# A change to a kernel

A Trainium2 kernel in raw Bass. Each change is traced through the code before it is run; then its result is given, and at the end why.

## The inputs

From the reference program:

~~~python
D_MODEL = 1024
BATCH = 1
SEQ = 512
DEPTH = 1
CHUNK = 64
Q_BLOCK = 128
EPS = 1e-6
DN_HEADS = 8
DN_DK = 128
DN_DV = 128
DN_CONV = 4
MLA_HEADS = 8
MLA_NOPE = 128
MLA_ROPE = 64
MLA_DV = 128
MLA_KV_RANK = 256
ROPE_THETA = 10000.0
D_FF = 2816
FFN_CONV = 3
DN_QK = DN_HEADS * DN_DK
DN_V = DN_HEADS * DN_DV
MLA_QD = MLA_HEADS * (MLA_NOPE + MLA_ROPE)
MLA_VD = MLA_HEADS * MLA_DV
IN_SPLITS = (DN_QK, DN_QK, DN_V, DN_V, DN_HEADS, DN_HEADS, MLA_QD, MLA_KV_RANK, MLA_ROPE, D_MODEL, D_MODEL)
D_IN = DN_QK * 2 + DN_V * 2 + DN_HEADS * 2 + MLA_QD + MLA_KV_RANK + MLA_ROPE + 2 * D_MODEL
HEAD_DIM = 64
RWKV_HEADS = 8
RWKV_WIDTH = RWKV_HEADS * HEAD_DIM
ATT_HEADS = 8
ATT_WIDTH = ATT_HEADS * HEAD_DIM
IDX_HEADS = 8
IDX_DIM = 64
DECAY_RANK = 64
AAA_RANK = 64
GATE_RANK = 128
MAX_TOPK = 256
D_FF_2 = ((8 * D_MODEL // 3 + 255) // 256) * 256
NORM_EPS = 1e-6
LNX_EPS = 64e-5
RWKV_COLS = 3 * RWKV_WIDTH + DECAY_RANK + AAA_RANK + GATE_RANK
ATT_COLS = 3 * ATT_WIDTH
def setup_inputs(seed=0):
    out = dict(first_inputs(seed))
    for name, value in second_inputs(seed + 1).items():
        if name != "x":
            out[name + "_2"] = value
    return out
def setup_inputs(seed=0):
    import zlib
    import numpy as np
    out = dict(_drawn_inputs(seed))
    spreads = {}
    factors = {'norm1_w': 7.674,
     'dn_norm_w': 8.0,
     'mla_kv_norm_w': 8.0,
     'mla_w_uk': 2.77,
     'mla_q_norm_w': 8.0,
     'mla_k_norm_w': 8.0,
     'norm2_w': 18.355,
     'ffn_conv_b': 25.565,
     'w_decay_up_2': 70.848,
     'k_k_2': 200.0,
     'k_a_2': 12.707,
     'lnx_g_2': 200.0,
     'lnx_b_2': 200.0,
     'norm1_g_2': 5.786,
     'w0_2': 26.568,
     'r_k_2': 6.86,
     'w_o_att_2': 23.841,
     'norm2_g_2': 64.0}
    for name, (base, spread) in spreads.items():
        noise = np.random.default_rng([zlib.crc32(name.encode()), seed]).standard_normal(out[name].shape)
        drawn = base * np.exp(spread * noise) if base else spread * noise
        out[name] = __import__('jax').numpy.asarray(drawn.astype(out[name].dtype))
    for name, factor in factors.items():
        out[name] = (out[name] * factor).astype(out[name].dtype)
    return out
~~~

## The kernel

This version passes the check below. Parts that the changes do not touch are left out, as marked.

~~~python
from contextlib import ExitStack
from itertools import chain
import numpy as np
import concourse.bass as bass
from concourse import mybir
F32 = mybir.dt.float32
F32R = mybir.dt.float32r
I32 = mybir.dt.int32
ALU = mybir.AluOpType
ACT = mybir.ActivationFunctionType
AX_X = mybir.AxisListType.X
P = 128
S = 512
D = 1024
KD = D // P
NT = S // P
H = 8
# ... lines 18 to 25 left out
LNX_EPS = 64e-5
NEG = -1e30
LOW = -3e38
# ... lines 29 to 36 stand in the diff
        self.bank_of, self.use_of, self.last = {}, {}, {}
        self.turns, self.uses = {}, [0] * 8
        self.steps, self.open = 0, []
        self.panels, self.release = {}, []
    def begin(self, key, banks):
        n = self.turns.get(banks, 0)
        self.turns[banks] = n + 1
        b = banks[n % len(banks)]
        self.bank_of[key], self.use_of[key] = b, self.uses[b]
        self.uses[b] += 1
        self.open.append(key)
    def end(self, key, part):
        if key is None:
            key = self.open.pop()
        elif key in self.open:
            self.open.remove(key)
        self.steps += 1
        self.last[key] = self.steps
        if part is not None:
            self.last[key + (part,)] = self.steps
    def panel(self, stage, i):
        if (stage, i) not in self.panels:
            self.panels[stage, i] = len(self.panels)
            self.release.append(0)
        return self.panels[stage, i]
class Counting:
    def wait_ge(self, *wanted):
        pass
    def then_inc(self, *told):
        pass
# ... lines 67 to 71 left out
def constants():
# ... lines 73 to 101 left out
    col = inv_mla[np.arange(P) % 32][:, None].astype(np.float32)
# ... lines 103 to 125 left out
def build(nc, a):
# ... lines 127 to 132 left out
    with ExitStack() as ctx:
# ... lines 134 to 136 left out
        def sem(name):
            if name not in sems:
                sems[name] = ctx.enter_context(nc.semaphore(name))
            return sems[name]
        with nc.sbuf_tensor("xT", [P, KD, S], F32) as xT:
# ... lines 142 to 146 left out
        with nc.sbuf_tensor("ar", [P, 50, S], F32) as ar:
# ... lines 148 to 151 left out
        trig = sb("trig", [P, 2, S])
        cols = sb("cols", [P, NCOLS])
        modT = sb("modT", [P, 48])
        amp = sb("amp", [P, 2, KD])
# ... lines 156 to 158 left out
        sm4 = sb("sm4", [P, 12, NT, 16])
        st = sb("st", [P, 64])
# ... lines 161 to 163 left out
        def col(name, i=0, n=1):
            return cols[:, COL_AT[name] + i:COL_AT[name] + i + n]
        def const(name):
            return cm[:, CONST_128.index(name), :]
        pe_done = sem("pe_done")
# ... lines 169 to 175 stand in the diff
            return ps[:, bank(name, i), :]
        split_before = {}
        def ahead(eng, name, i=0):
            if eng in split_before:
                split_before[eng](last[name, i])
        def filled(eng, name, i=0):
            ahead(eng, name, i)
            eng.wait_ge(pe_done, last[name, i])
        def read(name, i=0):
            return bank_read[bank(name, i)], use(name, i) + 1
        def emptied(eng, name, i=0):
            ahead(eng, name, i)
            eng.wait_ge(*read(name, i))
        def linker(eng, chain):
            n = [0]
            def link(ins, s=None, value=None):
                if s is None:
                    n[0] += 1
                    s, value = chain, n[0]
                ins.then_inc(s, 1)
                eng.wait_ge(s, value)
            return link
        def tile(i):
            return ar[:, i, :]
# ... lines 200 to 203 left out
        def h_mix(k):
# ... lines 205 to 219 left out
        AQ, AK, QI, KI, AV, SEL, SCO, WORK, REL, OA, MERGE = 4, 8, 12, 16, 18, 22, 25, 28, (29, 17), 35, 42
        OM_MU, OM_KA, EC, WI, TOP8 = 0, 14, 24, 56, 88
        QN, QR, KN, KR, MV, CKV, KROPE, KRW = 24, 32, 36, 44, 0, 8, 10, 11
# ... lines 223 to 228 left out
        CKV_HIGH, Y_HIGH, MERGE_HIGH = [12, 13], list(range(30, 34)), list(range(12, 20))
# ... lines 230 to 236 left out
        AB_X, AB_A, AB_E, AB_B, G, GC, EGC, KDEC, BE, BETA, AB_R = range(11)
        def tok(which, t, lo=0, n=8):
# ... lines 239 to 247 left out
        def tensor_program(pe, te, counting):
            mm, turn = te.matmul, te.transpose
            def begin(name, i=0, banks=ALL_BANKS):
                if counting:
                    jobs.begin((name, i), banks)
                if use(name, i):
                    pe.wait_ge(bank_read[bank(name, i)], use(name, i))
            def end(ins, job=None, part=None):
                if counting:
                    jobs.end(job, part)
                ins.then_inc(pe_done, 1)
# ... lines 259 to 269 left out
            def project(stage, src, jobs, ready=None, kt=KD, per=2, i0=0):
                for i in range(i0, i0 + jobs):
                    w = panel(stage, i // per, PANEL // kt)
                    begin(stage, i)
                    for k in range(kt):
                        if ready and i == 0:
                            pe.wait_ge(*ready(k))
                        ins = product(pst(stage, i), [x[:, k, (i % per) * P:(i % per + 1) * P] for x in w], src(k), k == 0, k == kt - 1)
                    end(ins)
                    done_with(stage, i // per)
# ... lines 280 to 303 left out
            def column_sums(name, i, squares, waits=(), sel="ones"):
# ... lines 305 to 348 left out
            def attention(name, units, score, value, smt, ptt, dense=None):
                n = len(units)
                banks = CHAIN_BANKS if dense else ALL_BANKS
                for u in range(n + 3):
# ... lines 353 to 358 left out
                    if 2 <= u < n + 2:
# ... lines 360 to 362 left out
                        for kt in range(qt + 1):
                            ins = turn(pst((name, "turn", u - 2))[:, kt * P:(kt + 1) * P],
                                                      tile(smt[(u - 2) % 4])[:, kt * P:(kt + 1) * P], const("ident"))
# ... lines 366 to 376 left out
            def feed_forward(sfx, norm):
                project("up" + sfx, h_ff, 44, lambda k: norm_step("low", norm, k))
                for p in range(4):
                    jobs = (2 * p, 2 * p + 1)
                    for s in range(3):
# ... lines 382 to 385 left out
                        for m, i in enumerate(jobs):
# ... lines 387 to 389 left out
                                kk = 8 * s + k
                                g = (tileR(G_HIGH + kk), tileR(G_LOW + kk)) if kk < NG else (hH[:, kk - NG, :], tileR(G_REST + kk - NG))
                                ins = product(pst("down" + sfx, i), [x[:, k, m * P:(m + 1) * P] for x in w], g, kk == 0, kk == NF - 1)
# ... lines 393 to 423 stand in the diff
                    if m == 9:
# ... lines 425 to 431 stand in the diff
                    mm(pst("gc")[:, t * 16:t * 16 + 8], const("utri"), tok(G, t), start=True, stop=True)
                    ins = mm(pst("gc")[:, t * 16 + 8:t * 16 + 16], const("ones"), tok(G, t), start=True, stop=True)
                end(ins)
                def gdn_job(what, t, hf):
                    c = slice(t * P, (t + 1) * P)
                    begin((what, t, hf))
                    for h in range(hf * HALF, (hf + 1) * HALF):
# ... lines 439 to 441 left out
                        else:
                            ins = turn(out, tile((K0 if what == "kt" else V0) + h)[:, c], const("ident"))
                    end(ins)
                for t in range(NT):
                    c = slice(t * P, (t + 1) * P)
                    for hf in range(2):
                        hs = range(hf * HALF, (hf + 1) * HALF)
                        begin(("gb", t, hf))
                        for h in hs:
                            ins = mm(heads4(("gb", t, hf))[:, h % HALF, :], tok(G, t, h, 1).to_broadcast([P, P]), const("utri"),
# ... lines 452 to 455 left out
                        for h in hs:
                            ins = mm(heads4(("bb", t, hf))[:, h % HALF, :], tok(BETA, t, h, 1).to_broadcast([P, P]), const("ident"),
# ... lines 458 to 464 left out
                    for hf in range(2):
                        begin(("ks", t, hf))
                        if t:
                            pe.wait_ge(sem("gdn_state"), 2 * t + hf + 1)
                        else:
                            pe.wait_ge(sem("gdn_state"), hf + 1)
# ... lines 471 to 491 left out
                    for hf in range(2):
                        begin(("su", t, hf))
                        for h in range(hf * HALF, (hf + 1) * HALF):
                            ins = mm(heads4(("su", t, hf))[:, h % HALF, :], heads(KD_ROW, h), heads(VN, h), start=True, stop=True)
                        end(ins)
                for h in range(H):
# ... lines 498 to 510 stand in the diff
                for h in range(H):
                    begin("uk", h)
                    for k in range(2):
# ... lines 514 to 519 stand in the diff
                                sel=[const("low64" if h % 2 else "top64"), const("ones")])
                w = panel("ukv", 1, D)
                for i in range(8):
# ... lines 523 to 528 left out
                for p in range(4):
                    pe.wait_ge(sem("qr_w"), p + 1)
                    begin("qrot", p)
                    end(mm(pst("qrot", p), const("rot"), tile(QR + p), start=True, stop=True))
                for h in range(H):
                    column_sums("kss", h, [tile(8), tile((14, 49)[h % 2])], [(sem("kr_sq"), 1), (sem("nope_sq"), H + h + 1)],
                                sel=[const("top64"), const("ones")])
                emptied(pe, "mv", 7)
                def score(out, h, qt):
                    if qt == 0:
                        pe.wait_ge(sem("k_scaled"), h + 1)
                    b = slice(64 * (h % 2), 64 * (h % 2) + 64)
# ... lines 541 to 543 left out
                def value(out, h, kt):
                    return out[:, 0:P], ar[:, MV + 2 * kt + h // 4, (h % 4) * P:(h % 4 + 1) * P]
                project("gate_dn0", h_mix, 2)
                attention("mla", UNITS, score, value, (12, 13, 14, 11), (15, 48),
                          chain(woven("gate_dn0", h_mix, 2, 2), woven("gate_mla0", h_mix, 4), woven("gate_dn1", h_mix, 2)))
# ... lines 549 to 561 left out
            def block_2():
# ... lines 563 to 670 left out
                    end(mm(pst("index", i)[:, 0:(qt + 1) * P], head64(tile(QI + h // 2), h)[:, qt * P:(qt + 1) * P],
                           head64(tile(KI), h)[:, 0:(qt + 1) * P], start=True, stop=True))
# ... lines 673 to 682 left out
                for i in range(8):
                    emptied(pe, "aq", i)
                    begin("arot", i)
                    end(mm(pst("arot", i), const("rot"), tile(AQ + i), start=True, stop=True))
                project("gate_a", h_mix, 8)
                project("yr", parts_in(Y_HIGH, range(RHO, RHO + 4)), 8, lambda k: part_ready("low", "y_rw", k), kt=4, per=4)
# ... lines 689 to 695 left out
                attention("dsa", UNITS, score, value, (30, 31, 32, 29), (33, 34), woven("gate_b", h_mix, 8))
                project("ya", parts_in(OA_HIGH, range(OA, OA + 4)), 8, lambda k: part_ready("low", "o_dsa", k), kt=4, per=4)
                project("wout", parts_in(MERGE_HIGH, range(MERGE, MERGE + 8)), 8, lambda k: part_ready("low", "merged", k))
# ... lines 699 to 707 left out
        block = ctx.enter_context(nc.Block())
        @block.sync
        def _(sp):
# ... lines 711 to 727 stand in the diff
                sp.dma_start(raw[:, n % RAW, :], a["panels"][PANEL_AT[stage] + i]).then_inc(panel_in[n % RAW], 16)
                if n == 1:
# ... lines 730 to 737 stand in the diff
                if (stage, i) == ("rkv", 1):
                    for i in range(KD):
                        emptied(sp, "down", i)
                    sp.dma_start(a["out"], xT[:]).then_inc(sem("x_kept"), 16)
                    sp.wait_ge(pe_done, last["rms3", 0])
                    sp.dma_start(lora[:], a["lora"]).then_inc(small2_in, 16)
                    sp.dma_start(wix[:], a["wix"]).then_inc(small2_in, 16)
                    sp.dma_start(trig[:], a["trig"]).then_inc(trig_in, 16)
                if (stage, i) == ("wout", 0):
                    sp.wait_ge(sem("x_kept"), 16)
                    sp.wait_ge(pe_done, last["gate_b", 7])
                    sp.dma_start(xT[:], a["out"]).then_inc(sem("x3_in"), 16)
            for i in range(0, KD, 2):
                sp.wait_ge(sem("y_out"), i + 2)
                sp.dma_start(a["out"][:, i:i + 2, :], xT[:, i:i + 2, :]).then_inc(out_sent, 16)
            sp.wait_ge(out_sent, 16 * (KD // 2))
# ... lines 754 to 757 left out
        def _(act):
# ... lines 759 to 823 left out
            def attention(name, units, scale, smt, ptt, out, between=None):
                n = len(units)
                for u in range(n + 3):
                    if u < n:
# ... lines 828 to 831 left out
                        link(af(tile(smt[u % 4])[:, 0:w], tile(smt[u % 4])[:, 0:w], ACT.Exp, bias=st[:, u % 4:u % 4 + 1],
                                scale=scale, accum_out=st[:, 4 + u % 4:5 + u % 4]), sem(f"{name}_exp"), u + 1)
                    if 2 <= u < n + 2:
# ... lines 835 to 839 left out
                        link(nc.scalar.copy(tile(ptt[(u - 2) % 2])[:, 0:w], pst((name, "turn", u - 2))[:, 0:w]), *read((name, "turn", u - 2)))
                    if u >= 3:
                        h, qt = units[u - 3]
                        filled(act, (name, "values", u - 3))
                        dst, src = out(h, qt, pst((name, "values", u - 3)))
                        link(nc.scalar.copy(dst, src), *read((name, "values", u - 3)))
# ... lines 846 to 852 left out
                    for i in (2 * p, 2 * p + 1):
                        high_gated(sfx, i)
                high_rest(sfx)
# ... lines 856 to 865 stand in the diff
                act.wait_ge(ab_in, 16)
                high(narrow[:, 0, :], wab[:].rearrange("p k c -> p (k c)"), sem("narrow_high"), 1)
                for i in range(24):
# ... lines 869 to 871 left out
                    if i == 19:
                        filled(act, "ab")
                        link(nc.scalar.copy(tile(V0 + 7)[0:16, :], pst("ab")[0:16, :]), *read("ab"))
                    if i in (7, 11, 15, 19):
                        rstds("l2", range(i - 7, i - 3), (28, 29, 30, 31), 1.0, sem("l2_rstd"), sem("qk_normed"),
                              power_bias=(col("qscale") if i < 15 else 0.0))
                act.wait_ge(sem("ab_dve"), 1)
                link(af(sm4[:, AB_E, :, 0:8], sm4[:, AB_A, :, 0:8], ACT.Exp, scale=-1.0))
                link(af(sm4[:, AB_R, 0, 8:16], col("a_log", 0, 8), ACT.Exp))
                link(af(sm4[:, AB_B, :, 0:8], sm4[:, AB_B, :, 0:8], ACT.Exp, scale=-1.0))
                link(af(sm4[:, AB_E, :, 8:16], sm4[:, AB_E, :, 0:8], ACT.Ln, bias=col("one")), sem("ab_act"), 1)
# ... lines 883 to 885 left out
                for t in range(NT):
# ... lines 887 to 893 left out
                    for hf in range(2):
                        filled(act, ("vn", t, hf))
                        link(nc.scalar.copy(pair(VN, hf), heads4(("vn", t, hf))), *read(("vn", t, hf)))
                    for hf in range(2):
                        filled(act, ("ot", t, hf))
                        link(nc.scalar.copy(ar[:, V0 + hf * HALF:V0 + (hf + 1) * HALF, t * P:(t + 1) * P],
                                            heads4(("ot", t, hf))), *read(("ot", t, hf)))
                for g in range(2):
                    rstds("onorm", range(4 * g, 4 * g + 4), (28, 29, 30, 31), 1.0 / P, sem("o_rstd"), sem("o_scaled"))
                for h in range(H):
                    filled(act, "z", h)
                    link(af(tile(Q0 + h), pst("z", h), ACT.Silu), *read("z", h))
                for i in range(3):
                    filled(act, "mkv", i)
                    link(nc.scalar.copy(tile(CKV + i), pst("mkv", i)), *read("mkv", i))
                for i in range(2):
                    link(af(tile(12 + i), tile(CKV + i), ACT.Square), sem("kv_sq"), i + 1)
                for i in range(12):
                    filled(act, "mq", i)
                    if i == 0:
                        act.wait_ge(sem("o_scaled"), 8)
                    link(nc.scalar.copy(tile(QN + i), pst("mq", i)), *read("mq", i))
# ... lines 916 to 922 stand in the diff
                            high(tileR(CKV_HIGH[k]), tile(CKV + k), *part_ready("high", "ckv", k))
                for p in range(4):
                    link(af(tile(MV + p), tile(QR + p), ACT.Square), sem("qr_sq"), p + 1)
                for h in range(H):
                    filled(act, "uk", h)
                    link(nc.scalar.copy(tile(KN + h), pst("uk", h)), *read("uk", h))
# ... lines 929 to 931 left out
                for i in range(8):
                    filled(act, "mv", i)
                    link(nc.scalar.copy(tile(MV + i), pst("mv", i)), *read("mv", i))
                link(af(tile(8), tile(KROPE), ACT.Square), sem("kr_sq"), 1)
# ... lines 936 to 941 left out
                def mla_between(u):
# ... lines 943 to 945 left out
                    if u % 4 == 0 and u >= 4:
                        name, m = WOVEN_GATES[u // 4 - 1]
                        filled(act, name, m)
                        link(nc.scalar.copy(tile(GATE[name][m]), pst(name, m)), *read(name, m))
                attention("mla", UNITS, 192 ** -0.5, (12, 13, 14, 11), (15, 48),
                          lambda h, qt, src: (tile(QN + h)[:, qt * P:(qt + 1) * P], src[:, 0:P]), mla_between)
                for j, (name, m) in enumerate(WOVEN_GATES):
# ... lines 953 to 974 left out
            def block_2():
# ... lines 976 to 981 left out
                for i in range(14):
                    emptied(act, *(("rkv", i) if i < 12 else ("wag", i - 12)))
                    if 4 <= i < 8:
                        link(af(tile(36 + i), tile(i), ACT.Square, scale=col("k_k", i - 4)), sem("kk_sq"), i - 3)
# ... lines 986 to 996 left out
                for p in range(4):
                    link(af(tile(36 + p), tile(36 + p), ACT.Exp, scale=-0.5, bias=col("ln1024")), sem("kk_rstd"), p + 1)
# ... lines 999 to 1041 left out
                    link(af(tile(REL[i % 2])[:, 0:w], pst("index", i)[:, 0:w], ACT.Relu), *read("index", i))
# ... lines 1043 to 1093 left out
        def _(dve):
            link = linker(dve, sem("dve_chain"))
            v = nc.vector
            tt, ts, stt = v.tensor_tensor, v.tensor_scalar, v.scalar_tensor_tensor
# ... lines 1098 to 1102 left out
            def lows(name, high_tiles, base):
                for k, t in enumerate(high_tiles):
                    low_part(name, k, t, base)
# ... lines 1106 to 1130 left out
            def inverse(name, t, levels, between, job):
                am, xtr, xx, mk, p1 = BASES[name]
                for hf in range(2):
                    dve.wait_ge(sem(f"{name}_masked0"), 2 * t + hf + 1)
                    link(tt(pair(xtr, hf), bm(const("ident")), pair(mk, hf), ALU.subtract), sem(f"{name}_xt0"), 2 * t + hf + 1)
# ... lines 1136 to 1145 left out
            def attention(name, units, scale, smt, bias, between=None):
                n = len(units)
                for u in range(n + 1):
                    if u < n:
# ... lines 1150 to 1157 left out
                        link(ts(st[:, u % 4:u % 4 + 1], st[:, 8 + u % 4:9 + u % 4], -scale, None, ALU.mult), sem(f"{name}_peak"), u + 1)
                    if u >= 1:
# ... lines 1160 to 1162 left out
                        r = st[:, 12 + (u - 1) % 4:13 + (u - 1) % 4]
                        link(v.reciprocal(r, st[:, 4 + (u - 1) % 4:5 + (u - 1) % 4]))
                        link(ts(tile(smt[(u - 1) % 4])[:, 0:w], tile(smt[(u - 1) % 4])[:, 0:w], r, None, ALU.mult), sem(f"{name}_probs"), u)
# ... lines 1166 to 1180 left out
            def tell(s, value):
                link(v.memset(st[:, 63:64], 0.0), s, value)
            def rope(dst, src, job, i, tmp):
                filled(dve, job, i)
                link(tt(tmp, pst(job, i), trig[:, 1, :], ALU.mult), *read(job, i))
                link(tt(dst, src, trig[:, 0, :], ALU.mult))
                link(tt(dst, dst, tmp, ALU.add))
            def block_1():
# ... lines 1189 to 1210 stand in the diff
                normed("rms1", tile(24), lambda i: amp[:, 0, i:i + 1], lambda i: modT[:, i:i + 1], lambda i: xL[:, i, :])
                dve.wait_ge(sem("narrow_high"), 1)
                link(low(narrow[:, 1, :], wab[:].rearrange("p k c -> p (k c)"), narrow[:, 0, :]), sem("narrow"), 1)
# ... lines 1214 to 1217 left out
                for m in range(12):
                    if m == 11:
                        filled(dve, "ab_turn")
                        ab = pst("ab_turn")[:, 0:64].rearrange("p (t c) -> p t c", c=16)
                        link(tt(sm4[:, AB_X, :, 0:8], ab[:, :, 0:8], bm(col("dt_bias", 0, 8), NT), ALU.add))
                        link(v.tensor_copy(sm4[:, AB_B, :, 0:8], ab[:, :, 8:16]), *read("ab_turn"))
                        link(ts(sm4[:, AB_A, :, 0:8], sm4[:, AB_X, :, 0:8], -1.0, None, ALU.mult))
                        link(tt(sm4[:, AB_A, :, 0:8], sm4[:, AB_X, :, 0:8], sm4[:, AB_A, :, 0:8], ALU.max), sem("ab_dve"), 1)
# ... lines 1226 to 1241 stand in the diff
                link(ts(sm4[:, AB_B, :, 0:8], sm4[:, AB_B, :, 0:8], 1.0, None, ALU.add))
                link(v.reciprocal(sm4[:, BETA, :, 0:8], sm4[:, AB_B, :, 0:8]), sem("beta_ready"), 1)
                filled(dve, "gc")
# ... lines 1245 to 1248 left out
                for hf in range(2):
                    link(v.memset(pair(ST, hf), 0.0), sem("gdn_state"), hf + 1)
                def gdn_job(what, t, hf):
                    h0 = hf * HALF
                    filled(dve, (what, t, hf))
                    dst, factor = {"kq": (ATT, pair(DT, hf)), "kt": (KD_ROW, bh(tok(KDEC, t, h0, 4))), "vt": (VB, bh(tok(BETA, t, h0, 4)))}[what]
                    link(tt(pair(dst, hf), heads4((what, t, hf)), factor, ALU.mult), *read((what, t, hf)))
                for t in range(NT):
                    for hf in range(2):
# ... lines 1258 to 1260 left out
                        link(tt(pair(DT, hf), pair(DT, hf), bm(const("neg_after")), ALU.add), sem("gb_masked"), n)
# ... lines 1262 to 1271 left out
                    for hf in range(2):
                        filled(dve, ("su", t, hf))
                        link(tt(pair(ST, hf), pair(ST, hf), bh(tok(EGC, t, 8 + hf * HALF, 4)), ALU.mult))
                        link(tt(pair(ST, hf), pair(ST, hf), heads4(("su", t, hf)), ALU.add), *read(("su", t, hf)))
                        tell(sem("gdn_state"), 2 * t + hf + 3)
# ... lines 1277 to 1308 stand in the diff
                    b = slice(64 * (h % 2), 64 * (h % 2) + 64)
                    link(stt(tile(QN + h), tile(QN + h), col("qn_nope"), rs, ALU.mult, ALU.mult))
                    link(stt(tile(QR + h // 2)[b, :], tile(QR + h // 2)[b, :], col("qn_rope")[b, :], rs[b, :], ALU.mult, ALU.mult),
                         sem("q_scaled"), h + 1)
                    if h % 2:
                        link(v.memset(st[:, 62:63], 0.0), sem("qr_w"), h // 2 + 1)
                for p in range(4):
                    rope(tile(QR + p), tile(QR + p), "qrot", p, tile(46 + p % 2))
                for h in range(H):
                    dve.wait_ge(sem("k_rstd"), h + 1)
                    rs = tile(RS_K[h % 4])
                    b = slice(64 * (h % 2), 64 * (h % 2) + 64)
                    link(stt(tile(KN + h), tile(KN + h), col("kn_nope"), rs, ALU.mult, ALU.mult))
                    link(tt(tile(KR + h // 2)[b, :], tile(KRW)[b, :], rs[b, :], ALU.mult), sem("k_scaled"), h + 1)
# ... lines 1323 to 1327 left out
                lows("o_mla", O_MLA_HIGH, QN)
                def gate(name, m):
                    if (name, m) in WOVEN_GATES:
                        dve.wait_ge(sem("gate_ready"), WOVEN_GATES.index((name, m)) + 1)
# ... lines 1332 to 1334 left out
                for fb in range(2):
# ... lines 1336 to 1340 left out
                    for m in range(4):
# ... lines 1342 to 1344 left out
                        link(tt(tile(MIX + 4 * fb + m), tile(MIX + 4 * fb + m), g, ALU.add), sem("mix"), 4 * fb + m + 1)
# ... lines 1346 to 1360 left out
            def block_2():
                link(ts(sm2[:, OM_MU:OM_MU + 14], col("mu", 0, 14), -1.0, 1.0, ALU.mult, ALU.add))
                link(ts(sm2[:, OM_KA:OM_KA + 4], col("k_a", 0, 4), -1.0, 1.0, ALU.mult, ALU.add))
                normed("rms3", tile(39), lambda i: col("norm1_2", i), None, lambda i: xL[:, i, :], (sem("x_kept"), 16))
# ... lines 1365 to 1378 left out
                for p in range(4):
# ... lines 1380 to 1382 left out
                    link(ts(tmp, tile(BT + p), col("k_a", p), sm2[:, OM_KA + p:OM_KA + p + 1], ALU.mult, ALU.add), sem("a_read"), p + 1)
                    link(tt(tile(KT + p), tile(KT + p), tmp, ALU.mult))
                    link(stt(tmp, tile(RHO + p), col("r_k", p), tile(KT + p), ALU.mult, ALU.mult), sem("bonus_in"), p + 1)
# ... lines 1386 to 1395 left out
                def rw_job(what, t, par):
                    if what in ("rn", "rb", "rk"):
                        dst, mask = {"rn": (NTR, "strict64"), "rb": (BRT, "incl64"), "rk": (KRT, "incl64")}[what]
# ... lines 1399 to 1437 left out
                for n, i in enumerate((4, 0, 1, 2, 3)):
                    rope(tile(QI + i), tile(QI + i), "irot", i, tile(39))
                    link(v.memset(st[:, 62:63], 0.0), sem("index_qk"), n + 1)
                for i in range(24):
                    q, h = i // 8, i % 8
                    w = (q + 2) * P
                    acc, wt = tile(SCO + q)[:, 0:w], sm2[:, WI + 8 * (q + 1) + h:WI + 8 * (q + 1) + h + 1]
                    emptied(dve, "index", i)
                    if h == 0:
                        link(ts(acc, tile(REL[i % 2])[:, 0:w], wt, None, ALU.mult), sem("index_used"), i + 1)
                    else:
                        link(stt(acc, tile(REL[i % 2])[:, 0:w], wt, acc, ALU.mult, ALU.add), sem("index_used"), i + 1)
                for q in range(3):
                    w = (q + 2) * P
                    acc, work, sel = (tile(i)[:, 0:w] for i in (SCO + q, WORK, SEL + q))
# ... lines 1453 to 1462 left out
                link(v.memset(st[:, 62:63], 0.0), sem("dsa_qk"), 1)
# ... lines 1464 to 1474 left out
                for m in range(8):
# ... lines 1476 to 1478 left out
                    link(tt(tile(MERGE + m), tile(MERGE + m), tile(GB[m]), ALU.add), sem("merged"), m + 1)
# ... lines 1480 to 1495 left out
                for i in range(KD):
                    link(stt(xT[:, i, :], xT[:, i, :], col("normf", i), tile(9), ALU.mult, ALU.mult), sem("y_out"), i + 1)
# ... lines 1498 to 1500 left out
        def _(pool):
# ... lines 1502 to 1504 left out
            lows = [0]
# ... lines 1506 to 1604 left out
TURN = [201.0 / 32.0]
# ... lines 1606 to 1608 left out
PI_IN = float(np.nextafter(np.float32(np.pi), np.float32(0)))
# ... lines 1610 to 1643 left out
def lay_out(i):
# ... lines 1645 to 1652 left out
    q, k, v, z, al, be, mq, ckv, kr, gd, gm = (w_in[:, at[j]:at[j + 1]] for j in range(11))
# ... lines 1654 to 1664 left out
    mq = mq.reshape(D, H, 192)
    nope, rope = mq[:, :, :128].reshape(D, 1024), mq[:, :, 128:].reshape(D, 512)
# ... lines 1667 to 1692 left out
~~~

## The check

Each version is built for the chip and then run in the instruction-level simulator with its race detector on. The run must end, and the outputs must be finite and agree with the reference within bounds. A version can fail by a data race, a semaphore race, a deadlock, NaN or inf, wrong values, a read of memory that it has not written, or a refusal by the build. The simulator fills memory that was never written with NaN and refuses most reads of bytes that still belong to an earlier tile.

## Change 1, to the kernel above

~~~diff
--- before.py
+++ after.py
@@ -29,8 +29,7 @@
 PANEL = 2048
 RAW = 2
 SPLIT = 2
-ADA_BASE = (8, 16, 34, 42)
-ADA_AFTER = (0, 1, 3, 4, 6, 7, 9, 10)
+ADA_BASE = (8, 16, 34, 42, 8, 32, 40, 32, 40, 32, 40, 32)
 L2_AFTER = {4: 0, 6: 1, 8: 2, 10: 3}
 class Jobs:
     def __init__(self):
@@ -169,7 +168,7 @@
         bank_read = [sem(f"bank{b}_read") for b in range(8)]
         panel_in = [sem(f"panel_in{s}") for s in range(RAW)]
         panel_high, panel_low = sem("panel_high"), sem("panel_low")
-        ada_in = [sem(f"ada_in{b}") for b in range(4)]
+        ada_in = [sem(f"ada_in{i}") for i in range(12)]
         cols_in, consts_in, x_in, small2_in, ab_in, pos_in, trig_in, out_sent = (
             sem(n) for n in ("cols_in", "consts_in", "x_in", "small2_in", "ab_in", "pos_in", "trig_in", "out_sent"))
         def pst(name, i=0):
@@ -393,31 +392,40 @@
                             end(ins, ("down" + sfx, i), s)
                         done_with("down" + sfx, 3 * p + s)
             def block_1():
-                def ada(i):
-                    if i == 0:
-                        pe.wait_ge(ada_in[0], 16)
-                    else:
-                        pe.wait_ge(sem("ada_used"), i)
+                def ada_rows(i):
+                    pe.wait_ge(ada_in[i], 16)
+                    begin("ada_rows", i)
+                    for k in range(KD):
+                        q = slice(32 * (k % 4), 32 * (k % 4) + 32)
+                        ins = mm(pst("ada_rows", i)[q, :], st[:, k:k + 1].to_broadcast([P, 32]), tile(ADA_BASE[i] + k), start=(k < 4), stop=(k >= 4))
+                    end(ins)
+                def ada_columns(i):
+                    emptied(pe, "ada_rows", i)
                     begin("ada", i)
                     for m in range(4):
-                        out, c = pst("ada", i)[:, m:m + 1], slice(m * P, (m + 1) * P)
-                        if i == 0:
-                            for k in range(KD):
-                                ins = mm(out, tile(ADA_BASE[0] + k)[:, c], st[:, k:k + 1], start=(k == 0), stop=(k == KD - 1))
-                        else:
-                            ins = mm(out, tile(32 + i % 2)[:, c], const("ones")[:, 0:1], start=True, stop=True)
+                        ins = mm(pst("ada", i)[:, m:m + 1], tile(29 + i)[:, m * P:(m + 1) * P], st[:, 61:62], start=True, stop=True)
+                    end(ins)
+                def ada(i):
+                    pe.wait_ge(sem("ada_used"), i - 3)
+                    begin("ada", i)
+                    for m in range(4):
+                        ins = mm(pst("ada", i)[:, m:m + 1], tile(48 + i % 2)[:, m * P:(m + 1) * P], const("ones")[:, 0:1], start=True, stop=True)
                     end(ins)
                 pe.wait_ge(sem("silu_c"), 1)
-                ada(0)
+                ada_rows(0)
+                ada_rows(1)
+                pe.wait_ge(sem("one_in_32"), 1)
+                ada_columns(0)
+                ada_columns(1)
+                ada_rows(2)
                 pe.wait_ge(consts_in, 16)
                 column_sums("rms1", 0, [tile(i) for i in (0, 6, 7)],
                             [norm_step("added", "rms1"), norm_step("squares", "rms1", 6), norm_step("squares", "rms1", 7)])
-                for i in range(1, 4):
-                    ada(i)
+                ada_columns(2)
+                ada_rows(3)
+                ada_columns(3)
                 for m in range(12):
                     project("qkv", h_mix, 2, lambda k: norm_step("low", "rms1", k), i0=2 * m)
-                    if m - 2 in ADA_AFTER:
-                        ada(4 + ADA_AFTER.index(m - 2))
                     if m in L2_AFTER:
                         for i in range(4 * L2_AFTER[m], 4 * L2_AFTER[m] + 4):
                             column_sums("l2", i, [tile(24 + i % 4)], [(sem("l2_sq"), i + 1)])
@@ -425,7 +433,6 @@
                         narrow_product("ab", 16, 1)
                     if m == 10:
                         narrow_turn("ab", tile(V0 + 7), 16)
-                ada(11)
                 pe.wait_ge(sem("g_ready"), 1)
                 begin("gc")
                 for t in range(NT):
@@ -498,13 +505,22 @@
                     column_sums("onorm", h, [tile(24 + h % 4)], [(sem("onorm_sq"), h + 1)])
                 project("z", h_mix, 8)
                 project("mkv", h_mix, 3)
+                ada(4)
+                ada(5)
                 project("mq", h_mix, 4)
+                ada(6)
                 column_sums("kvn", 0, [tile(12), tile(13)], [(sem("kv_sq"), i + 1) for i in range(2)])
-                project("mq", h_mix, 4, i0=4)
+                project("mq", h_mix, 2, i0=4)
+                ada(7)
+                project("mq", h_mix, 2, i0=6)
+                ada(8)
                 pe.wait_ge(sem("kr_w"), 1)
                 begin("krot")
                 end(mm(pst("krot"), const("rot"), tile(KRW), start=True, stop=True))
-                project("mq", h_mix, 4, i0=8)
+                project("mq", h_mix, 2, i0=8)
+                ada(9)
+                project("mq", h_mix, 2, i0=10)
+                ada(10)
                 w = panel("ukv", 0, D)
                 latent = parts_in(CKV_HIGH, [CKV, CKV + 1])
                 pe.wait_ge(*part_ready("low", "ckv", 1))
@@ -514,6 +530,7 @@
                         ins = product(pst("uk", h), [x[:, k, h * P:(h + 1) * P] for x in w], latent(k), k == 0, k == 1)
                     end(ins)
                 done_with("ukv", 0)
+                ada(11)
                 for h in range(H):
                     column_sums("qss", h, [tile(MV + h // 2), tile(MV + 4 + h % 4)],
                                 [(sem("qr_sq"), h // 2 + 1), (sem("nope_sq"), h + 1)],
@@ -711,17 +728,14 @@
             sp.dma_start(cols[:], a["cols"]).then_inc(cols_in, 16)
             sp.dma_start(cT[:], a["cT"]).then_inc(cols_in, 16)
             def load_ada(i):
-                if i >= 4:
-                    sp.wait_ge(sem("ada_used"), i - 2)
-                b = i if i < 4 else 2 + i % 2
-                sp.dma_start(ar[:, ADA_BASE[b]:ADA_BASE[b] + 8, :], a["ada"][i]).then_inc(ada_in[b], 16)
+                sp.dma_start(ar[:, ADA_BASE[i]:ADA_BASE[i] + 8, :], a["ada"][i]).then_inc(ada_in[i], 16)
             load_ada(0)
             load_ada(1)
             sp.dma_start(xT[:], a["xT"]).then_inc(x_in, 16)
             sp.dma_start(cm[:], a["cm"]).then_inc(consts_in, 16)
             load_ada(2)
             load_ada(3)
-            ada_loads = {1: 4, 2: 5, **{m + 3: 6 + j for j, m in enumerate(ADA_AFTER[:6])}}
+            ada_after = {("mkv", 1): 7, ("mq", 0): 8, ("mq", 1): 9, ("mq", 2): 10, ("mq", 4): 11}
             for (stage, i), n in panels.items():
                 if n >= RAW:
                     sp.wait_ge(panel_low, n - RAW + 1)
@@ -730,8 +744,16 @@
                     sp.dma_start(wab[:], a["wab"]).then_inc(ab_in, 16)
                     sp.dma_start(wide[:], a["wide"]).then_inc(sem("wide_in"), 16)
                     sp.dma_start(trig[:, 0, :].bitcast(I32), a["posb"]).then_inc(pos_in, 16)
-                if n in ada_loads:
-                    load_ada(ada_loads[n])
+                if (stage, i) == ("z", 3):
+                    for hf in range(2):
+                        filled(sp, ("su", NT - 1, hf))
+                    sp.wait_ge(sem("gdn_state"), 2 * NT + 2)
+                    load_ada(4)
+                    load_ada(5)
+                    load_ada(6)
+                if (stage, i) in ada_after:
+                    sp.wait_ge(sem("ada_used"), ada_after[stage, i] - 5)
+                    load_ada(ada_after[stage, i])
                 if (stage, i) == ("wo", 0):
                     sp.wait_ge(pe_done, last["gate_mla1", 3])
                     sp.dma_start(xT[:], a["xT"]).then_inc(x_in, 16)
@@ -856,10 +878,17 @@
             def block_1():
                 act.wait_ge(cols_in, 32)
                 link(af(st[:, 0:8], cT[:], ACT.Silu), sem("silu_c"), 1)
+                def ada_row(i):
+                    filled(act, "ada_rows", i)
+                    link(nc.scalar.copy(tile(29 + i), pst("ada_rows", i)), *read("ada_rows", i))
+                ada_row(0)
+                ada_row(1)
                 act.wait_ge(x_in, 16)
                 squares("rms1", 0)
+                ada_row(2)
                 logarithm_next()
                 rstd("rms1", 0, tile(24), tile(24), 1.0 / D, *norm_step("rstd", "rms1"))
+                ada_row(3)
                 split_before[act] = split
                 split(0)
                 high_input("rms1", lambda i: modT[:, i:i + 1])
@@ -916,7 +945,7 @@
                     if i == 3:
                         act.wait_ge(sem("angle"), 2)
                         for k in range(2):
-                            link(af(trig[:, k, :], tile(42 - k), ACT.Sin), sem("trig"), k + 1)
+                            link(af(trig[:, k, :], tile(30 - k), ACT.Sin), sem("trig"), k + 1)
                         rstd("kvn", 0, tile(14), tile(15), 1.0 / RANK, sem("kv_rstd"), 1)
                         for k in range(2):
                             act.wait_ge(sem("ckv"), k + 1)
@@ -1189,22 +1218,23 @@
                 dve.wait_ge(cols_in, 32)
                 dve.wait_ge(sem("silu_c"), 1)
                 def ada_products(i):
-                    b = i if i < 4 else 2 + i % 2
-                    dve.wait_ge(ada_in[b], 16 if i < 4 else 16 * (i // 2))
-                    if i >= 3:
+                    dve.wait_ge(ada_in[i], 16)
+                    if i >= 6:
                         filled(dve, "ada", i - 2)
-                    acc = tile(32 + i % 2)
-                    link(ts(acc, tile(ADA_BASE[b]), st[:, 0:1], None, ALU.mult))
+                    acc = tile(48 + i % 2)
+                    link(ts(acc, tile(ADA_BASE[i]), st[:, 0:1], None, ALU.mult))
                     for k in range(1, KD):
-                        ins = stt(acc, tile(ADA_BASE[b] + k), st[:, k:k + 1], acc, ALU.mult, ALU.add)
+                        ins = stt(acc, tile(ADA_BASE[i] + k), st[:, k:k + 1], acc, ALU.mult, ALU.add)
                         if k < KD - 1:
                             link(ins)
-                    link(ins, sem("ada_used"), i)
+                    link(ins, sem("ada_used"), i - 3)
                 def ada_out(i):
                     filled(dve, "ada", i)
                     link(tt(modT[:, 4 * i:4 * i + 4], pst("ada", i)[:, 0:4], col("b_ada", 4 * i, 4), ALU.add), *read("ada", i))
-                for i in range(1, 4):
-                    ada_products(i)
+                link(v.memset(st[:, 61:62], 0.0))
+                for q in range(3):
+                    link(v.memset(st[32 * q:32 * q + 1, 61:62], 1.0))
+                link(v.memset(st[96:97, 61:62], 1.0), sem("one_in_32"), 1)
                 for i in range(4):
                     ada_out(i)
                 link(stt(amp[:, 0, :], modT[:, 8:16], 1.0, col("norm1", 0, 8), ALU.add, ALU.mult))
@@ -1226,16 +1256,9 @@
                     for i in (2 * m, 2 * m + 1):
                         filled(dve, "qkv", i)
                         causal_conv("qkv", i, tile(Q0 + i), [col("conv", 4 * i + j) for j in range(4)], None, None)
-                    if m in ADA_AFTER:
-                        ada_products(4 + ADA_AFTER.index(m))
-                    if m - 3 in ADA_AFTER:
-                        ada_out(4 + ADA_AFTER.index(m - 3))
                     if m - 2 in L2_AFTER:
                         unit_heads(L2_AFTER[m - 2])
                 unit_heads(3)
-                ada_out(10)
-                ada_out(11)
-                link(stt(amp[:, 1, :], modT[:, 32:40], 1.0, col("norm2", 0, 8), ALU.add, ALU.mult))
                 dve.wait_ge(sem("ab_act"), 1)
                 link(stt(sm4[:, AB_X, :, 0:8], sm4[:, AB_X, :, 0:8], 0.0, sm4[:, AB_E, :, 8:16], ALU.max, ALU.add))
                 link(stt(sm4[:, G, :, 0:8], sm4[:, AB_X, :, 0:8], -1.0, bm(sm4[:, AB_R, 0, 8:16], NT), ALU.mult, ALU.mult), sem("g_ready"), 1)
@@ -1277,32 +1300,49 @@
                 for h in range(H):
                     dve.wait_ge(sem("o_rstd"), h + 1)
                     link(stt(tile(V0 + h), tile(V0 + h), col("dn_norm"), tile(28 + h % 4), ALU.mult, ALU.mult), sem("o_scaled"), h + 1)
+                ada_products(4)
+                ada_products(5)
+                dve.wait_ge(sem("wide_in"), 16)
+                dve.wait_ge(pos_in, 16)
+                link(v.tensor_copy(tile(28), trig[:, 0, :].bitcast(I32)))
+                link(ts(tile(28), tile(28), col("inv_freq"), None, ALU.mult))
+                for i in range(2):
+                    dst = tile(29) if i == 0 else tile(30)
+                    link(ts(tile(31), tile(28), 1.0 / (2 * np.pi), 0.25 * i, ALU.mult, ALU.add))
+                    link(ts(tile(31), tile(31), 12582912.0, None, ALU.add))
+                    link(ts(tile(31), tile(31), -12582912.0, None, ALU.add))
+                    link(stt(dst, tile(31), -TURN[0], tile(28), ALU.mult, ALU.add))
+                    link(stt(dst, tile(31), -TURN[1], dst, ALU.mult, ALU.add))
+                    link(stt(dst, tile(31), -TURN[2], dst, ALU.mult, ALU.add))
+                    if i:
+                        link(ts(dst, dst, float(np.float32(np.pi / 2)), None, ALU.add))
+                    link(ts(dst, dst, PI_IN, -PI_IN, ALU.min, ALU.max), sem("angle"), i + 1)
+                ada_products(6)
                 for h in range(H):
                     emptied(dve, "z", h)
                     link(tt(tile(V0 + h), tile(V0 + h), tile(Q0 + h), ALU.mult), sem("o_dn"), h + 1)
-                dve.wait_ge(sem("wide_in"), 16)
-                dve.wait_ge(pos_in, 16)
-                link(v.tensor_copy(tile(40), trig[:, 0, :].bitcast(I32)))
-                link(ts(tile(40), tile(40), col("inv_freq"), None, ALU.mult))
-                for i in range(2):
-                    dst = tile(41) if i == 0 else tile(42)
-                    link(ts(tile(43), tile(40), 1.0 / (2 * np.pi), 0.25 * i, ALU.mult, ALU.add))
-                    link(ts(tile(43), tile(43), 12582912.0, None, ALU.add))
-                    link(ts(tile(43), tile(43), -12582912.0, None, ALU.add))
-                    link(stt(dst, tile(43), -TURN[0], tile(40), ALU.mult, ALU.add))
-                    link(stt(dst, tile(43), -TURN[1], dst, ALU.mult, ALU.add))
-                    link(stt(dst, tile(43), -TURN[2], dst, ALU.mult, ALU.add))
-                    if i:
-                        link(ts(dst, dst, float(np.float32(np.pi / 2)), None, ALU.add))
-                    link(ts(dst, dst, PI_IN, -PI_IN, ALU.min, ALU.max), sem("angle"), i + 1)
+                ada_out(4)
+                ada_out(5)
+                ada_products(7)
                 dve.wait_ge(sem("kv_rstd"), 1)
                 for k in range(2):
                     link(stt(tile(CKV + k), tile(CKV + k), col("kv_norm", k), tile(15), ALU.mult, ALU.mult), sem("ckv"), k + 1)
                 lows("ckv", CKV_HIGH, CKV)
+                ada_out(6)
+                ada_products(8)
                 link(ts(tile(KRW), tile(KROPE), col("kn_rope"), None, ALU.mult), sem("kr_w"), 1)
+                ada_out(7)
+                ada_products(9)
+                ada_out(8)
                 dve.wait_ge(sem("trig"), 2)
-                rope(tile(KRW), tile(KRW), "krot", 0, tile(48))
+                rope(tile(KRW), tile(KRW), "krot", 0, tile(15))
                 link(v.memset(st[:, 62:63], 0.0), sem("k_rotated"), 1)
+                ada_products(10)
+                ada_out(9)
+                ada_products(11)
+                ada_out(10)
+                ada_out(11)
+                link(stt(amp[:, 1, :], modT[:, 32:40], 1.0, col("norm2", 0, 8), ALU.add, ALU.mult))
                 for h in range(H):
                     dve.wait_ge(sem("q_rstd"), h + 1)
                     rs = tile(RS_Q[h % 4])
~~~

### Trace

1. The hunks in order.
- Constants: `ADA_BASE` grows to 12 entries, `ADA_AFTER` goes.
- Semaphores: `ada_in` goes from 4 to 12, and `one_in_32` is new.
- PE start: `ada_rows`, `ada_columns` and a new `ada` replace the old `ada`. Jobs "ada_rows" 0..3 take PSUM banks; tiles 29..32 and `st[:, 61:62]` are read.
- PE in qkv: the woven `ada(4..11)` are removed.
- PE in MLA: `ada(4)`..`ada(11)` go between mkv, mq, krot and uk.
- SP: one load and one semaphore per chunk; loads 4..6 at ("z",3), loads 7..11 by `ada_after`.
- ACT: four `ada_row` copies; Sin reads tiles 30 and 29.
- DVE start: products 1..3 are removed, and the column of ones at partitions 0, 32, 64, 96 is added.
- DVE in qkv: products and outs are removed.
- DVE in MLA: angle work moves to tiles 28..31, products 4..11 are woven in, and the krot scratch becomes tile 15.

2. Does `ada_rows` sum correctly? For k=0 the output is rows 0..31 with start; k=1 rows 32..63; k=3 rows 96..127. k=4 returns to rows 0..31 without start, and k=7 ends rows 96..127. The Trainium skill's PSUM page says a start clears the written bits only in the bank and the quadrants written, so k=1's start leaves quadrant 0 alone. Each quadrant then holds the sum over k and k+4, repeated on 32 rows. `ada_columns` contracts tile 29+i with `st[:, 61:62]`, which is 1 at rows 0, 32, 64 and 96 and 0 elsewhere. That gives all eight k. It closes.

3. Is that column written before use? The zero memset and the first three one-row memsets are linked in turn, the last carries `sem("one_in_32"), 1`, and PE waits for it before `ada_columns(0)`. The starts 0, 32, 64 and 96 are quadrant starts. Closed.

4. Do the early waits close a cycle? ACT does rows 0, 1, then `squares`, row 2, `rstd`, row 3. PE does rows 0, 1, columns 0, 1, rows 2, the rms1 sum, columns 2, rows 3, columns 3. Row 2 needs only PE's rows 2. `rstd` needs the rms1 sum, which precedes columns 2. DVE's `ada_out(2)` precedes `normed`, as did the old `ada_out(1)`, whose PE job also followed the rms1 sum. No cycle appears.

Each "ada_rows" job is emptied once by `*read("ada_rows", i)`, and each "ada" job once by `ada_out`, so the bank counts hold.

5. Are loads 4, 5, 6 safe against the delta-net scratch? At ("z",3) SP waits for both last "su" jobs and `gdn_state` ≥ 2*4+2 = 10. `tell(sem("gdn_state"), 2 * t + hf + 3)` at t=3, hf=1 gives 6+1+3 = 10. The printed scratch readers on PE and DVE are past by then. Some lines of that stage are left out, so only this much is claimed.

6. Do the late waits close a cycle? `ada_used` is i-3. ("mkv",1) waits 2 (products 5); ("mq",0) waits 3 (products 6, which need PE's `ada(4)`, after mkv). The panel DMA of an entry is issued above its ada wait, so mkv 0..2 can run. ("mq",2) waits 5: products 8 need `kv_rstd`, which ACT gives at mq i=3 after kvn, and kvn follows `ada(6)` with `ada_used` ≥ 3. The panels for mq 0..3 are out by then. ("mq",4) waits 6: products 9 follow `ada_out(7)`, whose PE job follows mq 5, on panel 2. The printed lines show no cycle.

7. Who else writes tiles 8..15 while chunk 4 sits there? `CKV` is 8, and ACT runs
`filled(act, "mkv", i)` then `link(nc.scalar.copy(tile(CKV + i), pst("mkv", i)), ...)`, writing tiles 8, 9, 10, followed by Squares into 12 and 13. DVE reads `tile(ADA_BASE[4] + k)`, tiles 8..15, in `ada_products(4)`.

What orders ACT's copy after those reads? ACT waits for the PE job mkv 0. PE issues `project("mkv", h_mix, 3)` before `ada(4)`, so the `ada_used` wait inside `ada(4)` comes too late to help. ACT's own `act.wait_ge(sem("o_scaled"), 8)` stands later, in the mq loop, and products 4 come after `o_scaled` reaches 8 anyway.

SP's `ada_used` wait at ("mkv",1) stands below that panel's `dma_start`, so mkv 0 does not depend on it. mkv's banks were last emptied by ACT's z copies, which name no DVE step. So no printed line orders DVE's read of tile 8 against ACT's copy into it.

8. Could the DMA landing at least be ordered? load 4 is issued before panel ("mkv",0), but the Trainium skill's DMA page says two DMAs are ordered only by a completion semaphore. The gap against DVE's reads stays either way.

9. Tiles 32..39 hold chunks 5, 7, 9 and 11. `QN` is 24 and ACT copies mq i to `tile(QN + i)`, so mq 8..11 write 32..35 (`QR`). load 11 is issued at ("mq",4) once `ada_used` ≥ 6. mq 8 uses that same panel 4, whose DMA precedes the wait.

ACT's copy of mq 8 into tile 32 and the read of tile 32 in `ada_products(11)` are unordered. The copy can spoil chunk 11 before `ada_products(11)` has read it.

The uk 0..3 copies into `tile(KN + h)`, 36..39, precede PE's `ada(11)` wait, so they too are unordered with products 11.

10. Angle tiles: Sin at mq i=3 reads 30 and 29, and mq copies reach 28 only at i=4, after `angle` ≥ 2. DVE's scratch 28 and 31 is finished by then. Accumulators 48 and 49 are used in turn, with products i waiting for PE's "ada" i-2. Both close. `st[:, 0:8]` is rewritten by MLA attention only after DVE has passed product 11.

11. Weighing. The early row/column scheme is sound, no wait cycle was found, and no operand looks illegal. The first fault is ACT's mkv copy into tile 8 against DVE's read of chunk 4 there, with nothing ordering them. The second is mq 8..11 and uk 0..3 against the reads of chunk 11 in 32..39. The missing order does not depend on timing, so the race detector should report it before any value is compared. The forecast is a data race in SBUF.

Verdict before the run: it fails with a data race (chance of passing: 4 in 100).

### Result

The version failed with a data race.

~~~text
RaceCondition: Single-core race (core 0)
WRITE(ar) without proper synchronization with prior op READ(ar) which is DVE instruction #353, but this WRITE is only synchronized with DVE instructions through #348.
Prior Instruction I-16502 : DVE TensorScalarPtr wait:S[ada_in4]>=16 out=[dt.float32@ar_set+24576:[[25600, 128], [1, 512]]] in=[dt.float32@ar_set+4096:[[25600, 128], [1, 512]], dt.float32@st_set:[[64, 128], [1, 1]]] op0=AluOpType.mult reverse0=False op1=AluOpType.bypass reverse1=False apply_transpose=False is_tensor_scalar_addr=False is_scalar_tensor_tensor=False is_tensor_tensor_scan=False negate_second_output=False  update:S[dve_chain]++1
Current Instruction I-12897 : ACT TensorCopy wait:S[pe_done]>=293 out=[dt.float32@ar_set+4096:[[25600, 128], [1, 512]]] in=[dt.float32@ps_set+2048:[[4096, 128], [1, 512]]]  update:S[bank4_read]++1
~~~

## Trying a fix

Step 7 found this: DVE #353 reads tile 8 (`ar_set+4096`) in `ada_products(4)`; ACT's `mkv` 0 copy writes it, synchronized only through #348. Step 9 names the other collisions. PE must wait before `mkv` and `mq` 8. Load 10 also likely blocks the panel split before `kvn`.

~~~diff
--- before.py
+++ after.py
@@ -505,6 +505,6 @@
                     column_sums("onorm", h, [tile(24 + h % 4)], [(sem("onorm_sq"), h + 1)])
                 project("z", h_mix, 8)
+                ada(4)
                 project("mkv", h_mix, 3)
-                ada(4)
                 ada(5)
                 project("mq", h_mix, 4)
@@ -518,8 +518,8 @@
                 begin("krot")
                 end(mm(pst("krot"), const("rot"), tile(KRW), start=True, stop=True))
-                project("mq", h_mix, 2, i0=8)
                 ada(9)
-                project("mq", h_mix, 2, i0=10)
                 ada(10)
+                ada(11)
+                project("mq", h_mix, 4, i0=8)
                 w = panel("ukv", 0, D)
                 latent = parts_in(CKV_HIGH, [CKV, CKV + 1])
@@ -531,5 +531,4 @@
                     end(ins)
                 done_with("ukv", 0)
-                ada(11)
                 for h in range(H):
                     column_sums("qss", h, [tile(MV + h // 2), tile(MV + 4 + h % 4)],
@@ -736,5 +735,5 @@
             load_ada(2)
             load_ada(3)
-            ada_after = {("mkv", 1): 7, ("mq", 0): 8, ("mq", 1): 9, ("mq", 2): 10, ("mq", 4): 11}
+            ada_after = {("mkv", 1): 7, ("mq", 0): 8, ("mq", 1): 9, ("mq", 3): 10, ("mq", 4): 11}
             for (stage, i), n in panels.items():
                 if n >= RAW:
~~~

`ada(4)` waits for `ada_used` 1 before `mkv`, and `ada(11)` for 8 before `mq` 8 and `uk`, so each ACT copy follows the DVE reads through `pe_done`. Load 10 now stands below panel ("mq", 3), so that panel no longer waits for products 8 and `kv_rstd`. Counts are rebuilt from job order, and recounted bank waits close no cycle. Left-out Pool and split lines, or another overlap that the first race hid, remain the main risk. Chance of passing: 66 in 100.

The patched version passed the check.

The pass confirms the reordering in the simulator (not run on a chip). The patch cures the race. "PE must wait" is too strong: a wait on ACT for the same `ada_used` counts, before those copies, would order them too. It gives up overlap of `mq` 8..11 and `uk` with late products. Load 10's move guesses at left-out split lines, and the bank recount at `ALL_BANKS`. No hunk ran alone, so neither that stall nor the need for that move is proven.

## Why change 1 failed

The rule is the checker's, stated in its message: a write needs order after the earlier read. In the original kernel chunks 4 to 11 were used during qkv, and PE ran `ada(11)` before the gc job, so DVE's reads of every late chunk were over before `mkv`, `mq` or `uk` filled their tiles.

A chip could be harmed too: the Trainium skill's architecture page says engines run in parallel, synchronised only by semaphores, so ACT could overwrite chunk 4 before DVE reads it.

The trace in hindsight. The forecast before the run of change 1 was right, and step 7 decided it. One claim fails in step 10: "with products i waiting for PE's "ada" i-2". The code has `if i >= 6`, so products 4 and 5 do not wait; the accumulators still alternate safely from 6 on. In step 7 "mkv's banks were last emptied by ACT's z copies" rests on the left-out `ALL_BANKS`.

The result settles the mkv race. Step 9's races of mq 8..11 and uk 0..3 with chunk 11 were not run to a report. The patched version lacks them: PE waits for `ada_used` ≥ 8, product 11, before mq 8, and the mq 8..11 and uk copies on ACT wait for those later PE jobs. That step 6 found no cycle was not put to the test: the failing version stopped at the race, and the patched version has another order.

To carry over. When a weight load and its consumer are moved later into buffers that another engine will reuse, check that the reusing engine's write is ordered after the consumer's last read, by its own wait or through another engine's. For a read by an engine other than PE, a wait on a PE job gives that order only if PE itself waited for the read, directly or through another engine's increment, before it issued the job.
